# A change to a kernel

A Trainium2 kernel in raw Bass for eight cores. Each change is traced through the code before it is run; then its result is given, and at the end why.

## The inputs

From the reference program:

~~~python
D_MODEL = 1024
BATCH = 8
SEQ = 2048
DEPTH = 2
DEC_BATCH = 128
DEC_SEQ = 4
PAST_LEN = 16384
PAGE_SIZE = 128
EXPAND = 2
D_MIX = EXPAND * D_MODEL
D_A = D_MIX // 2
D_B = D_MIX - D_A
N_HEADS_A = 8
HEAD_DIM_A = D_A // N_HEADS_A
N_HEADS_B = 8
CONV_A_W = 31
CONV_B_W = 3
D_IN = 3 * D_A + 4 * D_B
RMS_EPS = 1e-6
LN_EPS = 1e-5
kernel_name = "hybrid_conformer_shortconv_decode_step"
def setup_inputs(seed: int = 0) -> dict:
    key = jax.random.key(seed)
    ks = jax.random.split(key, 14)
    f32 = jnp.float32
    x_prompt = jax.random.normal(ks[0], (BATCH, SEQ, D_MODEL), f32)
    x_sample = jax.random.normal(ks[1], (DEC_BATCH, DEC_SEQ, D_MODEL), f32)
    state_conv_a = 0.5 * jax.random.normal(ks[2], (DEPTH, DEC_BATCH, CONV_A_W - 1, D_A), f32)
    state_conv_b = 0.5 * jax.random.normal(ks[3], (DEPTH, DEC_BATCH, CONV_B_W - 1, D_B), f32)
    norm_g = 1.0 + 0.02 * jax.random.normal(ks[4], (DEPTH, D_MODEL), f32)
    w_in = jax.random.normal(ks[5], (DEPTH, D_MODEL, D_IN), f32) * D_MODEL ** -0.5
    conv_a_w = jax.random.normal(ks[6], (DEPTH, CONV_A_W, D_A), f32) * CONV_A_W ** -0.5
    conv_a_b = 0.01 * jax.random.normal(ks[7], (DEPTH, D_A), f32)
    ln_a_g = 1.0 + 0.02 * jax.random.normal(ks[8], (DEPTH, D_A), f32)
    ln_a_b = 0.01 * jax.random.normal(ks[9], (DEPTH, D_A), f32)
    conv_b_w = jax.random.normal(ks[10], (DEPTH, CONV_B_W, D_B), f32) * CONV_B_W ** -0.5
    w_out = jax.random.normal(ks[11], (DEPTH, D_MIX, D_MODEL), f32) * D_MIX ** -0.5
    final_g = 1.0 + 0.02 * jax.random.normal(ks[12], (D_MODEL,), f32)
    return {"x_prompt": x_prompt, "x_sample": x_sample,
            "state_conv_a": state_conv_a, "state_conv_b": state_conv_b,
            "norm_g": norm_g, "w_in": w_in, "conv_a_w": conv_a_w, "conv_a_b": conv_a_b,
            "ln_a_g": ln_a_g, "ln_a_b": ln_a_b, "conv_b_w": conv_b_w, "w_out": w_out,
            "final_g": final_g}
~~~

## The kernel

This version passes the check below. Parts that the changes do not touch are left out, as marked.

~~~python
from contextlib import ExitStack
import numpy as np
import concourse.bass as bass
import concourse.mybir as mybir
from concourse.bass_utils import run_bass_kernel_spmd
F32 = mybir.dt.float32
BF16 = mybir.dt.bfloat16
AF = mybir.ActivationFunctionType
ALU = mybir.AluOpType
N_CORES = 8
D = 1024
DEPTH = 2
SEQ = 2048
NS = 16
DS = 4
NSD = NS * DS
T = SEQ + NSD
KC = 8
WA = 31
WB = 3
RMS_EPS = 1e-6
LN_EPS = 1e-5
BLOCKS = [(0, 424), (424, 424), (848, 424), (1272, 424), (1696, 416)]
NB = len(BLOCKS)
BW = 424
NPL = SEQ - BLOCKS[-1][0]
NW = 10
HP = 16
HQ = NPL // 2
QN = SEQ // 2
UQ = HP + QN
UHN = (WA - 1) * NS
USW = NS * (WA - 1 + DS)
NM = 4
NT = 8
RW = BW + 4 * (NM - 1)
NR = 2
NSQ = 4
VHN = (WB - 1) * NS
VSW = NS * (WB - 1 + DS)
A, B = "A", "B"
class Rot:
    def __init__(self, ids):
        self.ids = list(ids)
        self.i = 0
    def next(self):
        v = self.ids[self.i % len(self.ids)]
        self.i += 1
        return v
def weight_order():
    order, at = [], {}
    for l in range(DEPTH):
        for j in range(8):
            at[A, l, j] = len(order)
            order += [("in", l, c) for c in (8 + j, j, 16 + j)]
            if j == 4:
                at["out", l, 0] = len(order)
                order += [("out", l, k) for k in range(4)]
        for j in range(8):
            at[B, l, j] = len(order)
            order += [("in", l, c) for c in (48 + j, 24 + j, 32 + j, 40 + j)]
            if j in (0, 3, 7):
                o = {0: 1, 3: 2, 7: 3}[j]
                at["out", l, o] = len(order)
                order += [("out", l, 4 * o + k) for k in range(4)]
    return order, at
W_ORDER, W_AT = weight_order()
def weight_user():
    user = {}
    for (kind, l, n), i in W_AT.items():
        if kind == A:
            for k, what in enumerate(("gate", "val", "z")):
                user[i + k] = (what, 8 * l + n, NB - 1)
        elif kind == B:
            for k, what in enumerate(("bz", "bg", "bc", "bh")):
                user[i + k] = (what, 8 * l + n, NB - 1)
        else:
            for k in range(4):
                user[i + k] = ("out", 4 * l + n, NB - 1, KC - 1)
    return user
W_USER = weight_user()
def weight_slots():
    slot, before, n = [], [], 0
    spare = {}
    for l in range(DEPTH):
        for j in (4, 5):
            for k in range(4):
                spare[W_AT[B, l, j] + k] = NW + 4 * (j - 4) + k
        for k in range(2):
            spare[W_AT["out", l, 3] + k] = NW + 8 + k
    held = {}
    for i in range(len(W_ORDER)):
        if i in spare:
            s = spare[i]
        else:
            s, n = n % NW, n + 1
        slot.append(s)
        before.append(held.get(s))
        held[s] = i
    return slot, before
W_SLOT, W_BEFORE = weight_slots()
W_COUNT = [W_SLOT[:i + 1].count(s) for i, s in enumerate(W_SLOT)]
def plan():
    out = []
    th, tt, d2, ac, rr, banks = Rot(range(2)), Rot(range(2)), Rot(range(2)), Rot(range(2)), Rot(range(3)), Rot(range(8))
    w = {"loaded": 0, "dead": 0}
    def add(what, *key, at=None):
        out.append((what, key, at))
    def wload(n, gate=None):
        for _ in range(n):
            i = w["loaded"]
            if i < len(W_ORDER) and (W_BEFORE[i] is None or W_BEFORE[i] < w["dead"]):
                add("wload", w["loaded"], at=gate)
                w["loaded"] += 1
    def wneed(i):
        wload(i - w["loaded"])
    def squares(n, b):
        for kp in range(4):
            add("sq", n, b, kp)
    def sums(n, b, bank):
        for kp in range(4):
            add("ss", n, b, kp, at=bank)
    def root(n, b):
        add("rr", n, b, at=rr.next())
    def stats(n, b, bank):
        squares(n, b)
        sums(n, b, bank)
        root(n, b)
    def apply(n, b, ks=range(KC)):
        for k in ks:
            add("ha", n, b, k)
    def final(b, ks, split=False):
        for k in ks:
            if split:
                add("fscale", b, k)
                add("fmul", b, k)
            else:
                add("fin", b, k)
            if k % 2:
                add("ystore", b, k // 2)
    def norm(n, b, ks):
        if n < DEPTH:
            apply(n, b, ks)
        else:
            final(b, ks)
    def conv(h, p, bk):
        for half in range(2):
            add("conv", h, p, half, at=bk[half])
        for half in range(2):
            add("cast", h, p, half, at=bk[half])
    bd = {}
    def mean(h, b, bank):
        add("mean", h, b, at=bank)
        add("d2", h, b, at=(bank, d2.next()))
        bd[h, b] = bank
    def var(h, b, bank):
        add("var", h, b, at=bank)
    def rstd(h, b, bank):
        add("rstd", h, b, at=(bank, 2 if b == NB - 1 else b % 2))
    tt_of = {}
    def norm_tt(h, b):
        tt_of[h, b] = tt.next()
        add("tt", h, b, at=(bd[h, b], tt_of[h, b]))
    def silu(h, b):
        add("silu", h, b, at=tt_of[h, b])
    def y(h, b):
        add("y", h, b, at=tt_of[h, b])
    th_of = {}
    def tanh(h, b, bank):
        th_of[h, b] = th.next()
        add("tanh", h, b, at=(bank, th_of[h, b]))
    def glu(h, b, bank):
        add("u", h, b, at=(bank, th_of[h, b]))
        add("copy", h, b)
    def pipe(at, b, cur, prev, prev2):
        tail = cur is None and b == 3
        if at == 0 and tail:
            var(prev, 4, 7)
            rstd(prev, 4, 7)
        if at == 1:
            if b == 3 and prev is not None and not tail:
                var(prev, 4, 7)
            if b == 1 and prev is not None:
                bk = (1, 7) if cur is not None else (6, 7)
                for i in range(2):
                    var(prev, 2 + i, bk[i])
                for i in range(2):
                    rstd(prev, 2 + i, bk[i])
            if b == 4 and cur is not None:
                for i in range(2):
                    var(cur, i, 2 + i)
                for i in range(2):
                    rstd(cur, i, 2 + i)
                if prev is not None:
                    rstd(prev, 4, 7)
            if b == 3 and cur is not None:
                conv(cur, 0, (4, 5))
            if b == 0 and prev is not None:
                conv(prev, 1, (4, 5))
            if b == 2 and prev is not None:
                conv(prev, 2, (6, 7))
            if b == 0 and prev is not None and prev != 0:
                y(prev, 0)
                y(prev, 1)
            if b == 2 and prev is not None:
                y(prev, 2)
                y(prev, 3)
            if b == 4 and cur is None:
                y(prev, 4)
        if at == 2:
            if b == 0 and prev is not None:
                mean(prev, 2, 4)
            if b == 2 and prev is not None:
                mean(prev, 4, 6)
            if b == 3 and cur is not None:
                mean(cur, 0, 4)
            if b == 1 and prev is not None:
                norm_tt(prev, 2)
                norm_tt(prev, 3)
            if b == 4 and cur is not None:
                norm_tt(cur, 0)
                norm_tt(cur, 1)
            if tail:
                norm_tt(prev, 4)
        if at == 3:
            if b == 0 and prev is not None:
                mean(prev, 3, 5)
            if b == 3 and cur is not None:
                mean(cur, 1, 5)
            if b == 0 and prev2 is not None:
                y(prev2, 4)
            if b == 1 and prev is not None:
                silu(prev, 2)
                silu(prev, 3)
            if b == 4 and cur is not None:
                silu(cur, 0)
                silu(cur, 1)
            if tail:
                silu(prev, 4)
    def late_single(b, prev2):
        if b == 0 and prev2 is not None:
            norm_tt(prev2, 4)
            silu(prev2, 4)
    def out_block(o, b, next_bank, hook=None):
        for m in range(KC):
            bk = next_bank()
            add("out", o, b, m, at=bk)
            add("add", o, b, m, at=bk)
            if hook is not None:
                hook(m)
    def samples(h):
        j = h % 8
        w["dead"] += 3
        if j == 7:
            wload(1)
        add("samp", h, 0)
        wload(1 if j == 7 else 2)
        add("samp", h, 1)
        if j < 7:
            add("hista", h + 1)
    step_banks = ((2, 3, 1), (0, 2, 3), (1, 0, 2), (3, 1, 2), (0, 1, 0))
    def first_head():
        wneed(3)
        bk = [((0, 1, 2), (3, 4, 5))[b % 2] for b in range(NB - 1)]
        def gate(b):
            add("gate", 0, b, at=bk[b][0])
        def value_z(b):
            add("val", 0, b, at=bk[b][1])
            add("z", 0, b, at=bk[b][2])
        def evac(b):
            tanh(0, b, bk[b][0])
            glu(0, b, bk[b][1])
            add("sz", 0, b, at=bk[b][2])
        stats(0, 0, 6)
        add("cw_a", 0)
        add("cw_b")
        add("bias", at=7)
        add("cbias", at=7)
        apply(0, 0)
        gate(0)
        stats(0, 1, 7)
        apply(0, 1)
        value_z(0)
        stats(0, 2, 6)
        apply(0, 2)
        gate(1)
        value_z(1)
        evac(0)
        evac(1)
        add("cmat16")
        add("prep", 0)
        stats(0, 3, 7)
        apply(0, 3)
        gate(2)
        value_z(2)
        stats(0, 4, 6)
        evac(2)
        apply(0, 4, range(4))
        gate(3)
        value_z(3)
        add("hista", 0)
        evac(3)
        wload(1, gate=("u", 0, 3))
        sg, sv, sz = step_banks[4]
        conv(0, 0, (6, 7))
        apply(0, 4, range(4, 8))
        add("hist", 0)
        add("gate", 0, 4, at=sg)
        tanh(0, 4, sg)
        mean(0, 0, 6)
        add("val", 0, 4, at=sv)
        glu(0, 4, sv)
        mean(0, 1, 7)
        add("z", 0, 4, at=sz)
        add("sz", 0, 4, at=sz)
        var(0, 0, 4)
        var(0, 1, 5)
        rstd(0, 0, 4)
        rstd(0, 1, 5)
        add("prep", 1)
        samples(0)
    def a_step(h, b, cur, prev, prev2):
        l, j = divmod(h, 8)
        sg, sv, sz = step_banks[b]
        def extra(at):
            if h == 1 and b == 0:
                if at == 0:
                    norm_tt(0, 0)
                    norm_tt(0, 1)
                elif at == 1:
                    silu(0, 0)
                    silu(0, 1)
                elif at == 2:
                    y(0, 0)
                    y(0, 1)
            if h == 8:
                if b == 0 and at == 2:
                    apply(1, 3, range(5))
                elif b == 0 and at == 3:
                    sums(1, 4, 6)
                    root(1, 4)
                elif b == 1 and at == 2:
                    apply(1, 3, range(5, KC))
                    apply(1, 4, range(2))
                elif b == 2 and at == 2:
                    apply(1, 4, range(2, 6))
                elif b == 3 and at == 0:
                    apply(1, 4, range(6, KC))
        pipe(0, b, cur, prev, prev2)
        extra(0)
        add("gate", h, b, at=sg)
        tanh(h, b, sg)
        pipe(1, b, cur, prev, prev2)
        late_single(b, prev2)
        extra(1)
        add("val", h, b, at=sv)
        glu(h, b, sv)
        pipe(2, b, cur, prev, prev2)
        extra(2)
        add("z", h, b, at=sz)
        add("sz", h, b, at=sz)
        pipe(3, b, cur, prev, prev2)
        extra(3)
        if b == NB - 1:
            samples(h)
        elif b == 2:
            wload((0, 2, 3, 3, 2, 3, 3, 3)[j], gate=("u", h, 2))
    pend = []
    def taps(h, b, acc):
        add("taps", h, b, at=acc)
    def flush():
        while pend:
            h, b = pend.pop(0)
            acc = ac.next()
            taps(h, b, acc)
            add("yb", h, b, at=acc)
    def b_step(h, b, first, mid=None, pre=None):
        l, j = divmod(h, 8)
        last = b == NB - 1
        prev = 8 * l + 7
        if first:
            bz, bg, bc, bh = ((2, 3, 0, 1), (0, 1, 2, 3), (0, 1, 2, 3), (2, 3, 0, 1), (0, 1, 2, 3))[b]
            pipe(0, b, None, prev, prev - 1)
        else:
            bz, bg = banks.next(), banks.next()
        add("bz", h, b, at=bz)
        if b == (2 if j < 4 else 4):
            add("bhist", h)
        if first:
            pipe(1, b, None, prev, prev - 1)
        add("szb", h, b, at=bz)
        if first:
            late_single(b, prev - 1)
        add("bg", h, b, at=bg)
        add("gbz", h, b, at=bg)
        if first:
            pipe(2, b, None, prev, prev - 1)
        if pend and pend[0][1] % 2:
            flush()
        if pre is not None:
            pre()
        if not first:
            bc = banks.next()
        slot = th.next()
        add("bc", h, b, at=bc)
        add("cg", h, b, at=(bc, slot))
        if mid is not None:
            mid()
        if not first:
            bh = banks.next()
        add("bh", h, b, at=bh)
        if first:
            pipe(3, b, None, prev, prev - 1)
        if j > 3 and b in (2, 4):
            add("carry", h, b)
        add("v", h, b, at=(bh, slot))
        if not first:
            flush()
        pend.append((h, b))
        if last and not first:
            flush()
    def last_heads(l):
        o, n = 4 * l + 3, l + 1
        end = n == DEPTH
        wneed(W_AT[B, l, 7] + 8)
        def out_squares(b):
            out_block(o, b, banks.next)
            squares(n, b)
        def sums_root(b):
            sums(n, b, banks.next())
            root(n, b)
        mids = {(4, 2): 0, (5, 2): 1, (6, 4): 2}
        pres = {(5, 3): 0, (6, 3): 1, (7, 4): 2}
        after = {(5, 3): (0, range(3)), (6, 2): (0, range(3, 6)), (6, 3): (0, range(6, 8)), (7, 2): (1, range(3)),
                 (7, 3): (1, range(3, 6)), (4, 4): (1, range(6, 8))}
        for blocks in ((0, 1), (2, 3), (4,)):
            for j in range(4, 8):
                for b in blocks:
                    mid = mids.get((j, b))
                    pre = pres.get((j, b))
                    b_step(8 * l + j, b, False, (lambda: out_squares(mid)) if mid is not None else None,
                           (lambda: sums_root(pre)) if pre is not None else None)
                    if (j, b) in after:
                        norm(n, *after[j, b])
                    if b == NB - 1:
                        w["dead"] += 4
                        wload(4)
        add("bstore", l)
        if end:
            final(2, range(4, KC), True)
            final(2, range(4))
        out_squares(3)
        if not end:
            norm(n, 2, range(4))
        def hook(m):
            if m == 4:
                sums_root(3)
                if end:
                    final(3, range(6, KC), True)
            if m % 2:
                add("sq", n, 4, m // 2)
        out_block(o, 4, banks.next, hook)
        w["dead"] += 4
        if end:
            sums(n, 4, banks.next())
            final(3, range(6))
            root(n, 4)
            final(4, range(KC))
        else:
            norm(n, 2, range(4, KC))
    add("consts")
    wload(1)
    wload(2, gate=("x", 0, 3))
    add("um")
    wload(2)
    b0_rot = ((2, 3, 6, 7, 0, 1), (0, 1, 4, 5, 6, 7, 2, 3), (0, 1, 4, 5, 2, 3), (2, 3, 4, 5, 0, 1), (0, 1, 4, 5, 6, 7, 2, 3))
    out_rot = ((0, 2, 3, 1), (1, 0, 2, 1, 0, 2, 3, 2), (3, 1, 0, 2), (0, 3, 2, 1), (2, 3, 1, 2, 3, 1, 0, 3))
    for l in range(DEPTH):
        for j in range(8):
            h = 8 * l + j
            if h == 0:
                first_head()
                continue
            prev = h - 1 if j else None
            prev2 = h - 2 if j > 1 else None
            wneed(W_AT[A, l, j] + (7 if j == 4 else 3))
            for b in range(NB):
                a_step(h, b, h, prev, prev2)
                if j == 4 and b >= 1:
                    out_block(4 * l, b - 1, Rot(out_rot[b]).next)
                if j == 5 and b == 0:
                    out_block(4 * l, NB - 1, Rot(out_rot[b]).next)
                    w["dead"] += 4
                if b == 0 and j == 0:
                    add("hista", h)
                    add("prep", h)
                if b == 3:
                    add("hist", h)
                    if j + 1 < 8:
                        add("prep", h + 1)
        if l == 0:
            add("histb")
        for j in range(4):
            h = 8 * l + j
            o = {0: 1, 3: 2}.get(j)
            wneed(W_AT[B, l, j] + (8 if o else 4))
            if l == 0 and j == 1:
                add("cw_a", 1)
            if l == 0 and j in (1, 3):
                add("oacopy", j // 2)
            for b in range(NB):
                if j == 0:
                    b_step(h, b, True)
                    if b == NB - 1:
                        w["dead"] += 4
                    wload(4)
                    out_block(4 * l + o, b, Rot(b0_rot[b]).next)
                    if b == 1:
                        add("astore", l)
                    if b % 2:
                        hp, bp = pend.pop(0)
                        acc = ac.next()
                        taps(hp, bp, acc)
                        add("yb", hp, bp, at=acc)
                    elif b == NB - 1:
                        flush()
                else:
                    b_step(h, b, False, (lambda: out_block(4 * l + o, b - 2, banks.next)) if o and b >= 2 else None)
                    if b == NB - 1:
                        w["dead"] += 4
                    wload(4)
            if o and j:
                out_block(4 * l + o, NB - 2, banks.next)
                out_block(4 * l + o, NB - 1, banks.next)
            if o:
                w["dead"] += 4
        last_heads(l)
    return out
PLAN = plan()
SIGNALS = {"taps": lambda h, b: 7 if b == NB - 1 else 3, "rr": lambda n, b: 2, "rstd": lambda h, b: 2,
           "samp": lambda h, half: 6,
           "u": lambda h, b: 5 if b == NB - 1 else 1, "v": lambda h, b: 5 if b == NB - 1 else 2 if h % 8 > 3 else 1}
def counts():
    table, total = {}, {}
    for what, key, _ in PLAN:
        total[what] = total.get(what, 0) + SIGNALS.get(what, lambda *k: 1)(*key)
        table[(what, *key)] = total[what]
    return table
COUNT = counts()
RR_SLOT = {key: at for what, key, at in PLAN if what == "rr"}
RR_BANK = {(key[0], key[1]): at for what, key, at in PLAN if what == "ss"}
D2_SLOT = {key: at[1] for what, key, at in PLAN if what == "d2"}
class Once:
    def __init__(self, engine):
        self.engine = engine
        self.seen = {}
    def wait_ge(self, sem, value):
        if self.seen.get(sem.num, 0) < value:
            self.engine.wait_ge(sem, value)
            self.seen[sem.num] = value
def build_nc():
    nc = bass.Bass("TRN2", target_bir_lowering=False)
    es = ExitStack()
    def din(name, shape, dt=F32):
        return nc.dram_tensor(name, list(shape), dt, kind="ExternalInput").ap()
    def dout(name, shape, dt=F32):
        return nc.dram_tensor(name, list(shape), dt, kind="ExternalOutput").ap()
    xT = din("xT", [128, KC * T])
    w_in_r = din("w_in_r", [DEPTH, 56, 128, 1024])
    w_out_r = din("w_out_r", [DEPTH, 16, 128, 1024])
    cw_a_d = din("cw_a", [128, DEPTH, 8, 2 * NM * NT])
    cw_b_d = din("cw_b", [128, DEPTH, 8, WB])
    vecs_d = din("vecs", [128, 72])
    hist_a_d = din("hist_a", [128, DEPTH, 8, UHN + WA])
    hist_b_d = din("hist_b", [128, DEPTH, 8, (WB - 1) * NS])
    sa_orig = din("sa_orig", [DEPTH, NS, WA - 1, D])
    cmat_d = din("cmat", [128, 160])
    um_d = din("um", [128, 4, 128])
    y_fm = dout("y_fm", [128, KC * T])
    oa_p = dout("oa_p", [128, DEPTH, 8, WA - 1])
    ob_p = dout("ob_p", [128, DEPTH, 8, WB - 1])
    oa_copy = dout("oa_copy", [DEPTH, NS, WA - 1 - DS, D])
    oa_new = dout("oa_new", [128, DEPTH, 8, NSD])
    ob_new = dout("ob_new", [128, DEPTH, 8, NSD])
    def sb(name, shape, dt):
        return es.enter_context(nc.sbuf_tensor(name, list(shape), dt))
    x_sb = sb("x_sb", [128, KC * T], F32)
    h_sb = sb("h_sb", [128, KC, T], BF16)
    y_sb = sb("y_sb", [128, 4, T], BF16)
    ubuf = sb("ubuf", [128, 2, UQ], BF16)
    vsam = sb("vsam", [128, VSW], BF16)
    usam = sb("usam", [128, USW], BF16)
    rep = sb("rep", [128, NR, NT, RW], BF16)
    wsl = sb("wsl", [128, NW, 1024], BF16)
    wc = sb("wc", [128, 2, NM * NT, 32], BF16)
    um = sb("um_sb", [128, 4, 128], BF16)
    sq = sb("sq", [128, NSQ, 2, BW], BF16)
    d2 = sb("d2", [128, 2, BW], BF16)
# ... lines 599 to 621 left out
    psum = es.enter_context(nc.psum_tensor("ps", [128, 8, 512], F32))
# ... lines 623 to 625 left out
    stage_sem = {what: es.enter_context(nc.semaphore("s_" + what)) for what in dict.fromkeys(s[0] for s in PLAN)}
    def dma_sem(name):
        return es.enter_context(nc.semaphore("d_" + name))
# ... lines 629 to 635 left out
    def done(what, *key, less=0):
        return stage_sem[what], COUNT[(what, *key)] - less
    def weight(i):
        return w_in[W_SLOT[i]], 16 * W_COUNT[i]
    def tile_of(i):
        return wsl[:, W_SLOT[i], :] if W_SLOT[i] < NW else spare[W_SLOT[i] - NW]
    def copied(h, p):
        n = 3 * h + p
        return rep_in[n % NR], 128 * (n // NR + 1)
    def bank(i, n):
        return psum[:, i, 0:n]
    def sz_slot(h, b):
        return b if b < NB - 1 else NB - 1 + h % 2
    def szb_slot(h, b):
        return b % 2 + 2 * (h % 2) if h % 8 > 3 and b < NB - 1 else sz_slot(h, b)
    def cols(b):
        return BLOCKS[b]
    def row(b, k):
        c0, n = BLOCKS[b]
        return x_sb[:, KC * c0 + k * n:KC * c0 + (k + 1) * n]
    def two_rows(b, q):
        c0, n = BLOCKS[b]
        return slice(KC * c0 + 2 * q * n, KC * c0 + (2 * q + 2) * n)
    def bias_of(h):
        return cbias[:, h:h + 1]
    def finals(b):
        return [(f, b, k) for k in range(KC) for f in ("fin", "fmul") if (f, b, k) in COUNT]
    def tensor(e):
        pe = Once(e)
        emptied = {}
        def claim(bk):
            if bk in emptied:
                pe.wait_ge(*done(*emptied[bk]))
        def project(i, l, b, bk, what):
            c0, n = cols(b)
            wt = tile_of(i)
            pe.wait_ge(*weight(i))
            claim(bk)
            for k in range(KC):
                pe.wait_ge(*done("ha", l, b, k))
                mm = e.matmul(bank(bk, n), lhsT=wt[:, k * 128:(k + 1) * 128], rhs=h_sb[:, k, c0:c0 + n],
                              start=(k == 0), stop=(k == KC - 1))
            mm.then_inc(stage_sem[what], 1)
        for what, key, at in PLAN:
# ... lines 680 to 691 left out
            elif what == "bias":
# ... lines 693 to 696 left out
                emptied[at] = ("cbias",)
            elif what in ("gate", "val", "z"):
                h, b = key
                l, j = divmod(h, 8)
                project(W_AT[A, l, j] + ("gate", "val", "z").index(what), l, b, at, what)
                emptied[at] = ({"gate": "tanh", "val": "u", "z": "sz"}[what], h, b)
            elif what in ("bz", "bg", "bc", "bh"):
                h, b = key
                l, j = divmod(h, 8)
                project(W_AT[B, l, j] + ("bz", "bg", "bc", "bh").index(what), l, b, at, what)
                emptied[at] = ({"bz": "szb", "bg": "gbz", "bc": "cg", "bh": "v"}[what], h, b)
            elif what == "conv":
                h, p, half = key
                n = HQ if p == 2 else BW
# ... lines 711 to 713 left out
                for m in range(NM):
                    for q in range(4):
                        t, off = 4 * half + q, 4 * (NM - 1 - m)
                        mm = e.matmul(psum[32 * q:32 * q + 32, at, 0:n], lhsT=wc[:, h % 2, NM * t + m, :],
                                      rhs=rep[:, (3 * h + p) % NR, t, off:off + n],
                                      start=(m == 0), stop=(m == NM - 1), tile_position=(0, 32 * q), skip_group_check=True)
                mm.then_inc(stage_sem["conv"], 1)
                emptied[at] = ("cast", h, p, half)
            elif what == "mean":
                h, b = key
                p, single = b // 2, b == NB - 1
# ... lines 725 to 733 left out
                if single:
                    pe.wait_ge(*done("cmat16"))
                    pe.wait_ge(*done("samp", h, 1))
                    mm = e.matmul(psum[:, at, NPL:cols(b)[1]], lhsT=cmat16[:], rhs=cbs[:], start=False, stop=True, skip_group_check=True)
                mm.then_inc(stage_sem["mean"], 1)
                emptied[at] = ("tt", h, b)
            elif what == "var":
# ... lines 741 to 760 left out
    def scalar(e):
        act = Once(e)
        root_free, th_free, sz_free, d2_free = {}, {}, {}, {}
        for what, key, at in PLAN:
# ... lines 765 to 805 left out
            elif what == "tanh":
                h, b = key
                bk, slot = at
                n = cols(b)[1]
                act.wait_ge(*done("gate", h, b))
                if slot in th_free:
                    act.wait_ge(*done(*th_free[slot]))
# ... lines 813 to 831 left out
            elif what == "d2":
                h, b = key
                bk, slot = at
                n = cols(b)[1]
                act.wait_ge(*done("mean", h, b))
                act.wait_ge(*done("cbias"))
                if slot in d2_free:
# ... lines 839 to 841 left out
            elif what == "rstd":
# ... lines 843 to 851 left out
                root_free[slot] = [("tt", h, b)]
            elif what == "silu":
                h, b = key
                n = cols(b)[1]
                act.wait_ge(vecs_in, 16)
                act.wait_ge(*done("tt", h, b))
                e.activation(out=tt_t[:, at, 0:n], in_=tt_t[:, at, 0:n], func=AF.Silu,
                             scale=vecs[:, 32 + h:33 + h], bias=vecs[:, 48 + h:49 + h]).then_inc(stage_sem["silu"], 1)
            elif what == "fscale":
                b, k = key
# ... lines 862 to 865 left out
    def vector(e):
        dve = Once(e)
        tt_free, acc_free = {}, {}
        for what, key, at in PLAN:
# ... lines 870 to 896 left out
            elif what == "prep":
# ... lines 898 to 901 left out
                if h > 1:
                    dve.wait_ge(*done("conv", h - 2, 2, 1))
                if h in (8, 9):
                    for user in ("bc", "bh"):
# ... lines 906 to 948 left out
            elif what == "cast":
                h, p, half = key
                n = HQ if p == 2 else BW
                dve.wait_ge(*done("conv", h, p, half))
                if p:
                    dve.wait_ge(*done("mean", h, 2 * p - 1))
                elif h:
                    dve.wait_ge(*done("mean", h - 1, NB - 1))
                e.tensor_copy(cb[:, half, 0:n], bank(at, n)).then_inc(stage_sem["cast"], 1)
            elif what == "tt":
# ... lines 959 to 969 left out
            elif what == "y":
                h, b = key
                l, j = divmod(h, 8)
                c0, n = cols(b)
                dve.wait_ge(*done("silu", h, b))
                dve.wait_ge(*done("sz", h, b))
                o = 4 * l + j // 4
# ... lines 977 to 1040 left out
                def tap(out, v, k, step):
                    wcol = cw_b[:, l, j, k:k + 1]
                    if k == 0:
                        ins = e.tensor_scalar_mul(out=out, in0=v, scalar1=wcol)
                    else:
                        dve.wait_ge(*done("taps", h, b, less=SIGNALS["taps"](h, b) - step))
                        ins = e.scalar_tensor_tensor(out=out, in0=v, scalar=wcol, in1=out, op0=ALU.mult, op1=ALU.add)
                    ins.then_inc(stage_sem["taps"], 1)
# ... lines 1049 to 1080 left out
    def gpsimd(e):
        pool = Once(e)
        for what, key, at in PLAN:
            if what == "wload":
                i, = key
                where, l, c = W_ORDER[i]
# ... lines 1087 to 1095 left out
                elif W_SLOT[i] >= NW:
                    pool.wait_ge(*done("conv", 8 * l + 7, 2, 1))
                e.dma_start(out=tile_of(i), in_=(w_in_r if where == "in" else w_out_r)[l, c]).then_inc(w_in[W_SLOT[i]], 16)
            elif what == "um":
                pool.wait_ge(x_in[NB - 1][3], 16)
                e.dma_start(out=um[:], in_=um_d).then_inc(um_in, 16)
            elif what == "samp":
# ... lines 1103 to 1125 left out
                if h and half == 0:
                    pool.wait_ge(*done("mean", h - 1, NB - 1))
                e.tensor_tensor(out=cbs[:, t0:t0 + 32], in0=prod[:, 0, :], in1=prod[:, 1, :], op=ALU.add).then_inc(stage_sem["samp"], 1)
            elif what == "fmul":
# ... lines 1130 to 1135 left out
    def sync(e):
# ... lines 1137 to 1140 left out
        for what, key, at in PLAN:
            if what == "copy":
# ... lines 1143 to 1148 left out
                if b % 2 == 0 and 3 * h + p >= NR:
                    hp, pp = divmod(3 * h + p - NR, 3)
                    sp.wait_ge(*done("conv", hp, pp, 1))
                if h == 8 and b == 0:
                    for what in ("bz", "bg", "bc", "bh"):
# ... lines 1154 to 1195 left out
_NC_CACHE = {}
def _get_nc():
    if "nc" not in _NC_CACHE:
        _NC_CACHE["nc"] = build_nc()
    return _NC_CACHE["nc"]
def _prep_shared(norm_g, w_in, conv_a_w, conv_a_b, ln_a_g, ln_a_b, conv_b_w, w_out, final_g):
# ... lines 1202 to 1222 left out
    def pv(v):
        return np.asarray(v, f).reshape(-1, 8, 128).transpose(2, 0, 1).reshape(128, -1)
# ... lines 1225 to 1228 left out
    cmat[:, 128:160] = 0.5 * np.tile(np.repeat(np.eye(16, dtype=f), 2, axis=1), (8, 1))
    return dict(w_in_r=w_in_r, w_out_r=w_out_r, cw_a=cw_a, cw_b=cw_b, vecs=vecs, cmat=cmat, um=um)
def _token_order():
    order = []
    for b in range(0, NB, 2):
        c0 = BLOCKS[b][0]
        c1 = c0 + 2 * BW if b + 1 < NB else SEQ
        order += list(range(c0, c1, 2)) + list(range(c0 + 1, c1, 2))
    return np.asarray(order + list(range(SEQ, T)))
# ... lines 1238 to 1287 left out
~~~

## The check

Each version is built for the chip and then run in the instruction-level simulator with its race detector on. The run must end, and the outputs must be finite and agree with the reference within bounds. A version can fail by a data race, a semaphore race, a deadlock, NaN or inf, wrong values, a read of memory that it has not written, or a refusal by the build. The simulator fills memory that was never written with NaN and refuses most reads of bytes that still belong to an earlier tile.

## Change 1, to the kernel above

~~~diff
--- before.py
+++ after.py
@@ -178,8 +178,39 @@
             var(prev, 4, 7)
             rstd(prev, 4, 7)
         if at == 1:
+            if b == 4 and cur is not None:
+                mean(cur, 1, 5)
+            if b == 1 and prev is not None:
+                mean(prev, 3, 5)
             if b == 3 and prev is not None and not tail:
                 var(prev, 4, 7)
+            if b == 0 and prev is not None and prev != 0:
+                silu(prev, 0)
+                silu(prev, 1)
+                if cur is None:
+                    y(prev, 0)
+                    y(prev, 1)
+            if b == 2 and prev is not None:
+                silu(prev, 2)
+                silu(prev, 3)
+                if cur is None:
+                    y(prev, 2)
+                    y(prev, 3)
+            if b == 4 and cur is None:
+                y(prev, 4)
+        if at == 2:
+            if b == 3 and cur is not None:
+                conv(cur, 0, (4, 5))
+            if b == 0 and prev is not None:
+                conv(prev, 1, (4, 5))
+                if prev != 0 and cur is not None:
+                    y(prev, 0)
+                    y(prev, 1)
+            if b == 2 and prev is not None:
+                conv(prev, 2, (6, 7))
+                if cur is not None:
+                    y(prev, 2)
+                    y(prev, 3)
             if b == 1 and prev is not None:
                 bk = (1, 7) if cur is not None else (6, 7)
                 for i in range(2):
@@ -193,48 +224,23 @@
                     rstd(cur, i, 2 + i)
                 if prev is not None:
                     rstd(prev, 4, 7)
-            if b == 3 and cur is not None:
-                conv(cur, 0, (4, 5))
-            if b == 0 and prev is not None:
-                conv(prev, 1, (4, 5))
-            if b == 2 and prev is not None:
-                conv(prev, 2, (6, 7))
-            if b == 0 and prev is not None and prev != 0:
-                y(prev, 0)
-                y(prev, 1)
-            if b == 2 and prev is not None:
-                y(prev, 2)
-                y(prev, 3)
-            if b == 4 and cur is None:
-                y(prev, 4)
-        if at == 2:
+            if tail:
+                norm_tt(prev, 4)
+        if at == 3:
             if b == 0 and prev is not None:
                 mean(prev, 2, 4)
             if b == 2 and prev is not None:
                 mean(prev, 4, 6)
             if b == 3 and cur is not None:
                 mean(cur, 0, 4)
+            if b == 0 and prev2 is not None:
+                y(prev2, 4)
             if b == 1 and prev is not None:
                 norm_tt(prev, 2)
                 norm_tt(prev, 3)
             if b == 4 and cur is not None:
                 norm_tt(cur, 0)
                 norm_tt(cur, 1)
-            if tail:
-                norm_tt(prev, 4)
-        if at == 3:
-            if b == 0 and prev is not None:
-                mean(prev, 3, 5)
-            if b == 3 and cur is not None:
-                mean(cur, 1, 5)
-            if b == 0 and prev2 is not None:
-                y(prev2, 4)
-            if b == 1 and prev is not None:
-                silu(prev, 2)
-                silu(prev, 3)
-            if b == 4 and cur is not None:
-                silu(cur, 0)
-                silu(cur, 1)
             if tail:
                 silu(prev, 4)
     def late_single(b, prev2):
@@ -254,7 +260,7 @@
         if j == 7:
             wload(1)
         add("samp", h, 0)
-        wload(1 if j == 7 else 2)
+        wload(2 if j == 7 else 3)
         add("samp", h, 1)
         if j < 7:
             add("hista", h + 1)
@@ -351,11 +357,11 @@
         add("gate", h, b, at=sg)
         tanh(h, b, sg)
         pipe(1, b, cur, prev, prev2)
-        late_single(b, prev2)
         extra(1)
         add("val", h, b, at=sv)
         glu(h, b, sv)
         pipe(2, b, cur, prev, prev2)
+        late_single(b, prev2)
         extra(2)
         add("z", h, b, at=sz)
         add("sz", h, b, at=sz)
@@ -364,7 +370,7 @@
         if b == NB - 1:
             samples(h)
         elif b == 2:
-            wload((0, 2, 3, 3, 2, 3, 3, 3)[j], gate=("u", h, 2))
+            wload((0, 1, 2, 2, 1, 2, 2, 2)[j], gate=("u", h, 2))
     pend = []
     def taps(h, b, acc):
         add("taps", h, b, at=acc)
@@ -389,12 +395,11 @@
         if first:
             pipe(1, b, None, prev, prev - 1)
         add("szb", h, b, at=bz)
-        if first:
-            late_single(b, prev - 1)
         add("bg", h, b, at=bg)
         add("gbz", h, b, at=bg)
         if first:
             pipe(2, b, None, prev, prev - 1)
+            late_single(b, prev - 1)
         if pend and pend[0][1] % 2:
             flush()
         if pre is not None:
~~~

### Trace

1. The diff, hunk by hunk.
 - `pipe`, `at == 1`: gains `mean(cur, 1, 5)` at b=4, `mean(prev, 3, 5)` at b=1, the `silu` pairs at b=0 and b=2, and the `y` calls for `cur is None`. Touches bank 5, the d2 and tt slots.
 - `pipe`, `at == 2`: gains the three `conv` calls (banks 4,5 and 6,7), the `y` pairs for a live `cur`, the `var`/`rstd` groups (banks 1,7 or 6,7, and 2,3) and the tail `norm_tt`.
 - `pipe`, `at == 3`: gains means 0, 2 and 4 (banks 4, 4, 6) and `norm_tt`; loses means 1 and 3 and the paired `silu`.
 - `samples`: one more `wload` between the two `samp` halves.
 - `a_step`, `b_step`: `late_single` moves behind `pipe(2, ...)`; the mid-head `wload` counts drop by one for j>0.

2. Every engine walks `PLAN` in order, and every count in `COUNT` comes from `PLAN`. A wait on an item earlier in the plan cannot close a cycle, so the test for a deadlock is whether any visible wait now points forward. New order per head h: conv0 at (h,b3,at2), mean0 (b3,at3), mean1 (b4,at1), var/rstd 0,1 (b4,at2), tt 0,1 (b4,at3). In head h+1: silu 0,1 (b0,at1), conv1 and y 0,1 (b0,at2), mean2 (b0,at3), mean3 (b1,at1), var/rstd 2,3 (b1,at2), tt 2,3 (b1,at3), silu 2,3 (b2,at1), conv2 and y 2,3 (b2,at2), mean4 (b2,at3), var4 (b3,at1), rstd4 (b4,at2). In head h+2, b0: tt4 and silu4 after at2, y4 at at3.

3. Is `cb` overwritten before its means have read it? `cast` waits `done("mean", h, 2 * p - 1)`, or `done("mean", h - 1, NB - 1)` for p=0. For p=1 that is mean1, at (h,b4,at1), before cast1 at (h+1,b0,at2). For p=2 it is mean3, at (h+1,b1,at1), before b2,at2. For p=0, mean4 of h-1 is at (h,b2,at3), before b3,at2. All point backward. Mean 2p-2 precedes mean 2p-1 on TensorE; the Trainium skill (tensor engine page) states that matmuls complete in program order, so one wait covers both.

4. Banks 4 and 5. Bank 4: conv0 half 0 → cast → mean0, held until tt0 at b4,at3; conv1 at the next b0,at2 claims `("tt", h, 0)`. Then cast → mean2 → tt2 at b1,at3 → the next conv0 at b3,at2. Bank 5: between conv1 at b0,at2 and mean3 at b1,at1 only its cast intervenes, and that is what `emptied` names. Does `out_block` enter at the first B head? `b0_rot[0]` is (2,3,6,7,0,1), without 4 or 5; `b0_rot[1]` has them, but runs after the whole b=1 step, hence after tt 2,3. Closed.

5. Banks 6 and 7, 1 to 3. mean4 holds 6 from (h+1,b2) to tt4 at (h+2,b0). Before conv2 at (h+2,b2) no steady A step claims 6. At the first B head, `b0_rot[0]` uses 6 after b=0, and `late_single` now sits inside that step behind `pipe(2, ...)`, still earlier. var(prev,2,6) at b=1 follows too. Bank 7: rstd4 at b4,at2 precedes var3 at b1,at2. var on bank 1 at b=1 comes after z on bank 1 at b=0 and its `sz`; b=1 itself uses (0,2,3). var on 2,3 at b=4 sits among gate 0, val 1, z 0. The branch that sets `emptied` for `var` is left out; whatever reader it names, the `rstd` calls still follow their vars in the plan.

6. Head 0 differs: its means 0 and 1 use 6 and 7, its vars 0 and 1 use 4 and 5. At h=1, b=0, tt(0,0), tt(0,1) come at `extra(0)`, silu at `extra(1)`, y at `extra(2)`. `prev != 0` suppresses the generic silu and y, so nothing is doubled. conv(0,1) claims 4 and 5 after rstd(0,0) and rstd(0,1); conv(0,2) claims 6 and 7 at b=2, after both tts. For h=8, `prev` is None, and silu(8,0) appears at h=9, b=0. For head 7 and head 15 the first B step emits silu and y at `pipe(1, ...)`.

7. d2 slots alternate over five means per head. mean2 reuses mean0's slot: var0 at b4,at2 precedes it. mean3 reuses mean1's likewise; mean4 reuses mean2's, var2 at b1,at2. The next mean0 reuses mean3's; the next mean1 reuses mean4's, var4 at b3,at1. No d2 has to wait for a later var.

8. tt slots, two. Say tt0→a, tt1→b. y0 and y1 at b0,at2 free both before `late_single` gives a to tt4 of the older head; y4 at at3 frees a. tt2→b and tt3→a at b1,at3, freed by y 2,3 at b2,at2. Had `late_single` stayed behind `pipe(1, ...)`, tt4 would precede y0; the diff moves it with y. With `cur is None`, y0 and y1 come at at1, tt4 after at2, y4 at at3; the tail tt is at b3,at2, after y2 and y3 at b2. Sound.

9. Is `sz` overwritten early? sz(h,0) shares slot 0 with y(h-1,0), emitted at at2, and `add("sz", ...)` follows at2. For b=2 the same holds. In B, `szb` follows `pipe(1, ...)`, which is why those y calls stay at at1. Slots 4 and 5 alternate by head; y(h-2,4) at (h,b0) precedes sz(h,4). The `out` order also holds: out(0,0) runs after j=4, b=1 and y(3,0) is at j=4, b=0; out(0,4) runs after j=5, b=0 and y(3,4) is at its at3.

10. `rep` has NR=2. copy(h,0) waits conv(h-1,1,1), which now stands after copy(h,0) in the plan: forward by position, as `glu` precedes `pipe(2, ...)`. Does it cycle? PE reaches conv(h-1,1) after val(h,0), which needs weights, `ha` and bank claims, not the copy. The conv needs the copies of (h-1,2) and (h-1,3), issued earlier on the sync queue. Its bank claims are rstd or tt from before. copy(h,2) waits conv(h-1,2,1) in the same way, needing only copy(h-1,4). copy(h,4) waits conv(h,0,1), at b=3. Step 2's rule needed this exception; no cycle follows.

11. `prep(h+1)`, after b=3 of h, waits conv(h-1,2,1) at b2,at2: earlier. samp(h,0) waits mean(h-1,4) at (h,b2,at3): earlier. In layer 0 the spare weight loads in slots `NW` to `NW + 7` wait conv(7,2,1), issued in B head 0, b=2, before the loader reaches index 52.

12. Weight loads. Main slots give `W_BEFORE[i] = i - 10` early on, so i may load while i ≤ dead+9. `loaded`: 5, 6 in first_head; samples(0) 9; h=1: 10, then 13; h=2: 15, 18; h=3: 19 (blocked at i=19, limit 18), then 22; h=4: 22, 25 (wneed is 19); h=5: 27, 30; h=6: 32, 35; h=7: 35, then 36 and 38, limit 37 for i. B head 0 needs 36. At its b=4, dead is 32 and loads reach 42. Layer 1 starts at 80; h=8 gives 83; h=9 84, 87; h=10 88, 91; h=11 91, 94 with 91 needed for h=12; h=15 ends at 110 with 108 needed. The third load in `samples` waits at worst for z of the same head, e.g. i=37 on user 27 = z(7,4), already issued. mean(h,4), which needs samp(h,1), is a head later.

13. rstd slots: 0 and 1 are freed by tt 2,3 (b1,at3) before b4,at2, and by tt 0,1 before b1,at2; slot 2 by tt4 at b0. The branches for `rstd`, `tt`, `y` and `u` are partly left out; their printed parts agree with this order.

14. Weighing: no bank, slot or weight traced above is claimed before its reader is ahead in the plan, apart from the copy/conv pair, which closes in step 10. The riskiest new access is tt4 of the older head in a tt slot just used by y; it is closed by `late_single(b, prev2)` following `pipe(2, b, cur, prev, prev2)`. What remains is the unseen waits. The forecast is a pass; a deadlock would be the next likeliest.

Verdict before the run: it passes the check (chance of passing: 88 in 100).

### Result

The version passed the check. It also gave the right result on a Trainium2 chip.

## Why change 1 passed

A near version deadlocked:

~~~text
DeadlockException: Deadlock detected!
simulate(): machine quiescent with 5 timeline(s) still parked — deadlock:
  Core 0: DVE waits for an instruction of its own.
  Core 0: DVE is stuck at I-11383 (EventSemaphore, just before kernel.py:966): s_y (Sem131) is 4 and must be >= 5. DVE I-11397 (TensorTensor, kernel.py:978) would add 1, but comes 14 instructions after this wait, on the same engine; 75 more instructions would add to it.
  Core 0: PE is stuck at I-675 (EventSemaphore, just before kernel.py:731): s_cast (Sem122) is 8 and must be >= 9. DVE I-11392 (TensorCopy, kernel.py:956) would add 1, but comes 9 instructions after I-11383, where DVE is stuck; 87 more instructions would add to it.
[cut]
~~~

From that version to this one:

~~~diff
--- before.py
+++ after.py
@@ -188,7 +188,13 @@
                 silu(prev, 0)
                 silu(prev, 1)
+                if cur is None:
+                    y(prev, 0)
+                    y(prev, 1)
             if b == 2 and prev is not None:
                 silu(prev, 2)
                 silu(prev, 3)
+                if cur is None:
+                    y(prev, 2)
+                    y(prev, 3)
             if b == 4 and cur is None:
                 y(prev, 4)
@@ -198,11 +204,12 @@
             if b == 0 and prev is not None:
                 conv(prev, 1, (4, 5))
-                if prev != 0:
+                if prev != 0 and cur is not None:
                     y(prev, 0)
                     y(prev, 1)
             if b == 2 and prev is not None:
                 conv(prev, 2, (6, 7))
-                y(prev, 2)
-                y(prev, 3)
+                if cur is not None:
+                    y(prev, 2)
+                    y(prev, 3)
             if b == 1 and prev is not None:
                 bk = (1, 7) if cur is not None else (6, 7)
@@ -351,9 +358,9 @@
         tanh(h, b, sg)
         pipe(1, b, cur, prev, prev2)
-        late_single(b, prev2)
         extra(1)
         add("val", h, b, at=sv)
         glu(h, b, sv)
         pipe(2, b, cur, prev, prev2)
+        late_single(b, prev2)
         extra(2)
         add("z", h, b, at=sz)
@@ -389,10 +396,9 @@
             pipe(1, b, None, prev, prev - 1)
         add("szb", h, b, at=bz)
-        if first:
-            late_single(b, prev - 1)
         add("bg", h, b, at=bg)
         add("gbz", h, b, at=bg)
         if first:
             pipe(2, b, None, prev, prev - 1)
+            late_single(b, prev - 1)
         if pend and pend[0][1] % 2:
             flush()
~~~

The easiest place to break is the two-slot rotation of `tt` (`Rot(range(2))`), because, where `cur` is not None, the change moves `y(prev, 0)` and `y(prev, 1)` from `pipe(1, ...)` to `pipe(2, ...)`. Slots go tt(0,0)→0, tt(0,1)→1, tt(0,2)→0, tt(0,3)→1, tt(1,0)→0, tt(1,1)→1, and tt(0,4) at h=2, b=0 takes slot 0 again. It therefore needs y(1,0), the fifth `y`.

In the near version `late_single(b, prev2)` stood right after `pipe(1, ...)`, ahead of that `y`. The message shows this: DVE waits at I-11383 for `s_y` 5 with 4 reached, and the increment is I-11397, 14 instructions later on the same queue. The ninth `s_cast`, I-11392, sits behind the same wait, so PE stops too; likely this is mean(1,2) waiting for cast(1,1,0).

The passing version puts `late_single(b, prev2)` after `pipe(2, b, cur, prev, prev2)`, so both `y` calls come first. The rule is that an engine working one queue in order cannot wait for its own later instruction. The code gives the order (each engine walks `PLAN`), the message the stuck wait. The `tt` wait itself is in left-out lines; the message places it.

The trace in hindsight. The forecast was right. Step 8 decided it: it named both slots and said that with `late_single` behind `pipe(1, ...)`, "tt4 would precede y0", which is the near version's deadlock. Step 1 slips: the `y` calls for `cur is None` at `at == 1` and the tail `norm_tt` at `at == 2` are not gained, since the kernel before the change already had them there; no later step rests on it. Recounting step 12's loads gives the same values, 38 after head 7, 80 entering layer 1 and 110 after head 15. Step 10's forward wait of copy on conv holds: the run ended. Step 8 rested on a slot wait in the left-out part of `tt`; the message shows a wait on `s_y` there. Steps 5 and 13 rested partly on the left-out `var`, `rstd` and `u` branches; for those the pass settles only that this version runs through.

To carry over. When a call that frees a rotating slot is moved later on an in-order engine, recount which later user on that engine takes the slot next, and check that it still comes after the freeing call.
